# Two-layer modulated trunk with differential attention, gated convolution and gated feed-forward blocks

A Trainium2 kernel in Tile, and a series of changes to it. Each change is traced through the code, then its result is given.

The kernel carries eight transposed tiles `xt` through six blocks. Each block is a list of `Step` objects, and `run` issues them in order together with their splits, loads and delayed callbacks. Weights arrive by DMA in the eight `raw` slots, and ScalarE and VectorE split them into `wh` and `wl` units for three-product matmuls into PSUM. A start phase before `run` builds half 0 (columns 0 to 3) of the first norm's shift and scale: row `k` of `w_ada` is either multiplied on the PE by `start_row` or summed on VectorE by `start_macs`, and `box0["pe", 0]` says which. `start_row(0, None, ...)` adds the VectorE sum to the same PSUM banks, and `start_vectors` reads them. Dependencies between engines are tracked per tile and enforced by generated semaphores, and a tile's slot is released after its last access.

## The inputs

The reference program's inputs, by name, type and shape:

~~~text
x: float32 [1, 256, 1024]
c: float32 [1, 1024]
norm_g: float32 [2, 3, 1024]
w_ada: float32 [2, 1024, 9216]
b_ada: float32 [2, 9216]
ffn_wg: float32 [2, 2, 1024, 2816]
ffn_wu: float32 [2, 2, 1024, 2816]
ffn_wd: float32 [2, 2, 2816, 1024]
w_in_ab: float32 [1, 1024, 2048]
qk_norm_g: float32 [1, 2, 64]
lambda_q1: float32 [1, 64]
lambda_k1: float32 [1, 64]
lambda_q2: float32 [1, 64]
lambda_k2: float32 [1, 64]
subln_g: float32 [1, 128]
pool_w: float32 [1, 4, 128, 128]
pool_scale: float32 [1, 512]
w_out_ab: float32 [1, 1024, 1024]
w_in_c: float32 [1, 1024, 3072]
conv_w: float32 [1, 3, 1024]
w_out_c: float32 [1, 1024, 1024]
~~~

## The kernel

This version passes the check below. Parts that the changes do not touch are left out, as marked.

~~~python
import math
from contextlib import ExitStack
import concourse.bass as bass
import concourse.tile as tile
from concourse import mybir
from concourse.masks import make_identity
from concourse._compat import with_exitstack
F32 = mybir.dt.float32
F32R = mybir.dt.float32r
BF16 = mybir.dt.bfloat16
I32 = mybir.dt.int32
AF = mybir.ActivationFunctionType
ALU = mybir.AluOpType
AX = mybir.AxisListType
PSUM = bass.MemoryType.PSUM
ENG = mybir.EngineType
P = 128
D = 1024
T = 256
TX = T + 2
KT = D // P
DFF = 2816
NMOD = 9
EPS = 1e-6
HEADS = 4
QK = 64
LAM_INIT = 0.8 - 0.6 * math.exp(0.0)
NF = DFF // P
OWN = 14
DOWN = (8, 8, 6)
SLOT = 2048
UBUF = 5
RAW_UNITS = 10
WARM, WIDE = (11, 9, 14), (P, 64)
FETCH = 4
X1, X2 = 14, 12
LEADS = 14
FIRST = {3: range(0, 2), 4: range(2, 5), 5: range(5, 8)}
LHOLD = 5.0
PEROWS = (2, 4)
NEG = -1.0e30
ADAB, RAWB = 4, 8
RATE, LATENCY = 0.36e6, 2.0
COST, COST_MM, BURST = 0.6, 0.109, 2.0
LANDED = 8.0
DELAY = {"q": (2, 3), "o": (2, 1), "n": (3, 4, 2, 1), "w": (3, 4, 2, 1), "z": (1, 3)}
RTICK, MTICK = 0.0, (1.0, 0.6, 0.6, 0.6)
HOLD = (3.0, 0.0, 1.0, 1.0, 2.5, 0.5, 1.0, 1.0)
HOLD_ATT = (-0.3, -0.9, 2.5, 1.0, 2.5, 0.5, 1.0, 1.0)
LEAD = (12.0, 8.5, 8.5)
TURN = (2.5, 1.0)
TURNB = 1
ATT = (
    ("q00", 0), ("q01", 0), ("q02", 0), ("q03", 0),
    ("q10", 0), ("q11", 0), ("q12", 0), ("t00", 0),
    ("t01", 0), ("q13", 0), ("s0", 0), ("v0", 0),
    ("z0", 0), ("vt", 0), ("v1", 0), ("s1", 0),
    ("t10", 0), ("t11", 0), ("z1", 0), ("w0", 0),
    ("s2", 0), ("w1", 0), ("d0", 0), ("a0", 0),
    ("a1", 0), ("s3", 0), ("d1", 1.0), ("d2", 1.0),
    ("w2", 0), ("d3", 1.0), ("o0", 0), ("d4", 1.0),
    ("a2", 0), ("w3", 0), ("d5", 1.0), ("a3", 0),
    ("e0", 1.0), ("e1", 1.0), ("e2", 1.0), ("o1", 0),
    ("d6", 0), ("f0", 0), ("d7", 0), ("f1", 0),
    ("e3", 0), ("f2", 0), ("f3", 0),
)
PSUMS = ("q03", "q10", "q11", "q12")
SQB = 4
RATES = ((0, 0.8), (2, 1.2), (2, 0.95), (2, 0.75), (2, 0.8), (2, 0.8))
class Step:
    def __init__(self, pe, raw=None, post=None, lo=None, ticks=1.0, enter=None, cost=None, keep=0, native=False):
        self.pe, self.raw, self.post, self.lo, self.ticks, self.enter = pe, raw, post, lo, ticks, enter
        self.cost = (COST if raw is None else 24 * COST_MM) if cost is None else cost * COST_MM
        self.keep, self.hold, self.w, self.native = keep, 0.0, None, native
@with_exitstack
def trunk(ctx: ExitStack, tc: tile.TileContext, x, c, norm_g, w_ada, b_ada, ffn_wg, ffn_wu, ffn_wd,
# ... lines 77 to 79 left out
    const = ctx.enter_context(tc.tile_pool(name="const", bufs=1))
    rawp = ctx.enter_context(tc.tile_pool(name="rawp", bufs=RAWB))
    unitp = ctx.enter_context(tc.tile_pool(name="unitp", bufs=UBUF))
    hp = ctx.enter_context(tc.tile_pool(name="hp", bufs=1))
    scr = ctx.enter_context(tc.tile_pool(name="scr", bufs=2))
    adap = ctx.enter_context(tc.tile_pool(name="adap", bufs=ADAB))
    ps_u = ctx.enter_context(tc.tile_pool(name="ps_u", bufs=3, space=PSUM))
    ps_m = ctx.enter_context(tc.tile_pool(name="ps_m", bufs=1, space=PSUM))
    ps_a = ctx.enter_context(tc.tile_pool(name="ps_a", bufs=4, space=PSUM))
    ctx.enter_context(tc.manual_schedule(engines={ENG.PE, ENG.DVE, ENG.Activation, ENG.Pool, ENG.SP}))
    count = [0]
    def nm(s):
        count[0] += 1
        return f"{s}_{count[0]}"
    def banks2(tag):
        return [bank(ps_a, "acc") for _ in range(2)]
    def bank(pool, tag):
        if tag == "misc":
            pay()
        return pool.tile([P, 512], F32, name=nm(tag), tag=tag)
    stack = [None]
    def phase(name):
        if stack[0] is not None:
            stack[0].__exit__(None, None, None)
        stack[0] = tc.tile_pool(name=nm(name), bufs=1, reuse_waits="tile")
        return stack[0].__enter__()
    owed, background = [], []
    def pay():
        while owed:
            owed.pop(0)()
    rows = [None, const.tile([P, P], F32, name="rows1")]
    c_sb = const.tile([P, KT], F32, name="c_sb")
    nc.sync.dma_start(out=c_sb, in_=c[0].rearrange("(p k) -> p k", k=KT))
    cact = const.tile([P, KT], F32, name="cact")
    nc.scalar.activation(out=cact, in_=c_sb, func=AF.Silu)
    c2_sb = const.tile([P, 2 * KT], F32, name="c2_sb")
    cact2 = const.tile([P, 2 * KT], F32, name="cact2")
    ident = const.tile([P, P], F32, name="ident")
    make_identity(nc, ident)
    ones = const.tile([P, P], F32, name="ones")
    nc.gpsimd.memset(ones, 1.0)
    params = const.tile([P, 2 * P], F32, name="params")
    nb = NMOD * KT
    NOFF = nb
    BOFF = (0, P)
    COFF, PSOFF, SBOFF, QOFF = P + nb, P + nb + 24, P + nb + 28, P + nb + 29
    eps = const.tile([P, 1], F32, name="eps")
    nc.gpsimd.memset(eps, EPS)
    rtile = const.tile([P, TX], F32, name="rtile")
    nc.gpsimd.memset(rtile[:, T:TX], 1.0)
    xt = [const.tile([P, T], F32, name=f"xt{t}") for t in range(KT)]
# ... lines 131 to 137 left out
    GROUPS = [((0, 2), (0, 3)), ((0, 4),), ((0, 5),), ((0, 6), (0, 7)), ((0, 8), (1, 8))]
    GROUPS += [((1, i), (1, i + 1)) for i in range(0, 8, 2)]
    NEEDED = (0, 0, 1, 1, 2, 2, 3, 3, 4)
    def rows_of(group):
        return KT * len(group)
    def ada_steps(group):
        n = len(group)
        acc = adap.tile([P, D], F32, name=nm("acc"), tag="acc", bufs=1)
        for r in range(rows_of(group)):
# ... lines 147 to 150 left out
        raw = const.tile([P, n, KT], F32, name=nm("modr"))
        end = clock[0]
        for h in range(2):
# ... lines 154 to 158 left out
            def reduce(pt=pt, h=h):
                nc.vector.tensor_reduce(out=raw[:, :, 4 * h:4 * h + 4],
                                        in_=pt.rearrange("p (t g v) -> p v t g", t=4, v=n), axis=AX.X, op=ALU.add)
                for v, (layer, i) in enumerate(group):
                    if h:
                        m = mods[(layer, i)] = const.tile([P, KT], F32, name=nm("mod"))
                        b0 = BOFF[layer] + i * KT
                        nc.vector.tensor_tensor(out=m, in0=raw[:, v, :], in1=params[:, b0:b0 + KT], op=ALU.add)
            owed.append(reduce)
    clock, landed = [0.0], [0.0]
    fetched, pieces = [], [(group, r) for group in GROUPS for r in range(rows_of(group))]
    def transfer(words):
        landed[0] = max(landed[0], clock[0]) + words * P * 4 / RATE
        return landed[0] + LATENCY
    def fetch():
        while pieces and len(fetched) < ADAB:
            group, r = pieces.pop(0)
            layer, i = group[0]
            w = adap.tile([P, D], F32, name=nm("adaw"), tag="adaw")
            cols, k = slice(i * D, (i + len(group)) * D), rows_of(group)
            if len(group) == 1:
                src = w_ada[layer][:, cols].rearrange("(p r) n -> p r n", r=k)[:, r, :]
            elif layer == group[1][0]:
# ... lines 182 to 184 left out
            nc.sync.dma_start(out=w, in_=src)
            fetched.append((transfer(D), w))
    pace, due = [0.0, 0.0], [None]
    def advance():
# ... lines 189 to 203 left out
    def flush():
        while background and background[0][0] <= need[0]:
            advance()
        pay()
    need, cap = [0], [len(GROUPS)]
    def schedule(upto, rate, most=len(GROUPS)):
        def go():
            need[0], cap[0] = upto, most
            pace[:] = rate
        return go
    def scale_vec(layer, j):
        v = const.tile([P, KT], F32, name=nm("gsc"))
# ... lines 216 to 219 left out
    def gate_vec(layer, i, half):
        if not half:
            return mods[(layer, i)]
        h = const.tile([P, KT], F32, name=nm("hg"))
        nc.vector.tensor_scalar(out=h, in0=mods[(layer, i)], scalar1=0.5, scalar2=None, op0=ALU.mult)
        return h
    def load_raw(src, nk, ncol):
        t = rawp.tile([P, SLOT], F32, name=nm("raw"), tag="raw")
# ... lines 228 to 230 left out
    class Load:
        def __init__(self, src, nk, ncol):
            self.args, self.v = (src, nk, ncol), None
        def get(self):
            if self.v is None:
                self.v = load_raw(*self.args)
                transfer(self.args[1] * self.args[2])
            return self.v
        def part(self, pick):
            return Part(self, pick)
    class Part:
        def __init__(self, load, pick):
            self.load, self.pick = load, pick
        def __call__(self):
            return self.pick(self.load.get())
    def mm(ps, w, xs, start, stop, ks=None):
        wh, wl = w
        ks = range(len(xs)) if ks is None else ks
        n = 3 * len(ks)
        i = 0
        for k in ks:
            xh, xl = xs[k]
            for a, m in ((wh, xh), (wl, xh), (wh, xl)):
                nc.tensor.matmul(ps, lhsT=a[:, k, :], rhs=m, start=start and i == 0, stop=stop and i == n - 1,
                                 skip_group_check=True)
                i += 1
    def mm2(bank_, w, xs, start, stop, ks):
        wh, wl = w
        both = bank_.rearrange("p (a t) -> p a t", a=2)
        for i, k in enumerate(ks):
            x = xs[k]
            nc.tensor.matmul(both, lhsT=wh[:, i, :], rhs=x, start=start and i == 0, stop=False, skip_group_check=True)
            nc.tensor.matmul(bank_[:, 0:T], lhsT=wl[:, i, :], rhs=x[:, 0, :], start=False, stop=stop and i == len(ks) - 1,
                             skip_group_check=True)
    def split_act(tile_, src):
        hi, lo = tile_[:, 0, :], tile_[:, 1, :]
        nc.scalar.copy(hi, src)
        def low():
            nc.vector.tensor_tensor(out=lo, in0=src, in1=hi.bitcast(F32), op=ALU.subtract)
        return low
    def side_tile(side, t, width=TX):
        v = hp.tile([P, 2 * TX], F32R, name=nm("xp"), tag=f"p{side}{t}")
        return v[:, 0:2 * width].rearrange("p (a t) -> p a t", a=2)
    steps, splits, lead_loads = [], [], []
    done = [0, 0, 0]
    def add(step):
        steps.append(step)
        return step
    def shaped(t, r):
        v = t[:, 0:math.prod(r.shape[1:])]
        if len(r.shape) == 4:
            return v.rearrange("p (a s n) -> p a s n", a=r.shape[1], s=r.shape[2])
        return v.rearrange("p (a b) -> p a b", a=r.shape[1])
    live = [0]
    def split_high(until):
        while done[0] < len(splits) and splits[done[0]].at + splits[done[0]].hold <= until:
            s = splits[done[0]]
            if live[0] >= UBUF:
                break
            live[0] += 1
            r = s.raw()
            hi = unitp.tile([P, 1024], F32R, name=nm("wh"), tag="wh")
            nc.scalar.copy(shaped(hi, r), r)
            s.w = (r, hi)
            done[0] += 1
    def split_low(until, pool_until):
        while done[1] < done[0]:
            s = splits[done[1]]
            pool = s.lo == "pool"
            if s.at + s.hold > (pool_until if pool else until):
                break
            r, hi = s.w
            size = math.prod(r.shape[1:])
            lo = unitp.tile([P, 1024], F32R, name=nm("wl"), tag="wl")
            done[1] += 1
            eng = nc.gpsimd if pool else nc.vector
            eng.tensor_tensor(out=shaped(lo, r), in0=r, in1=shaped(hi, r).bitcast(F32), op=ALU.subtract)
            s.w = [v[:, 0:size].rearrange("p (a b) -> p a b", a=r.shape[1]) for v in (hi, lo)]
    def plan():
        t = 0.0
        for s in steps:
            s.at = t
            t += s.cost
            if s.raw is not None and not s.native:
                splits.append(s)
    def run():
        later, order, left, freed = {}, [], {}, {}
        for s in steps:
            if s.raw is not None:
                if s.raw.load not in left:
                    order.append(s.raw.load)
                    left[s.raw.load] = 0
                left[s.raw.load] += 1
        ahead = [0, 0]
        def loads():
            for d in splits[ahead[1]:done[1]]:
                left[d.raw.load] -= 1
            ahead[1] = done[1]
            while ahead[0] < len(order) and (ahead[0] < RAWB or left[order[ahead[0] - RAWB]] == 0):
                order[ahead[0]].get()
                ahead[0] += 1
        for i, s in enumerate(steps):
            clock[0] = s.at
            if s.enter is not None:
                s.enter()
            pay()
            split_high(s.at + LEAD[0])
            split_low(s.at + LEAD[1], s.at + LEAD[2])
            loads()
            for f in later.pop(i, ()):
                f()
            if s.native:
                s.pe(s.raw())
                left[s.raw.load] -= 1
            else:
                s.pe(s.w) if s.raw is not None else s.pe()
            if s.raw is not None and not s.native:
                freed[i + s.keep] = freed.get(i + s.keep, 0) + 1
            s.w = None
            live[0] -= freed.pop(i, 0)
            for delay, f in s.post() or () if s.post is not None else ():
                later.setdefault(i + delay, []).append(f)
            clock[0] += s.cost
            tick(s.ticks)
        for i in sorted(later):
            for f in later[i]:
                f()
    def rsqrt(v, w, pool):
        s = scr.tile([P, 16], I32, name=nm("rs_s"), tag="rs_t")[:, 0:w]
        y = scr.tile([P, 16], F32, name=nm("rs_y"), tag="rs_y")[:, 0:w]
        t = scr.tile([P, 16], F32, name=nm("rs_t"), tag="rs_t")[:, 0:w]
# ... lines 362 to 375 left out
    def mean_rsqrt(src, w, n, pool=False):
        v = scr.tile([P, 16], F32, name=nm("var"), tag="var")[:, 0:w]
# ... lines 378 to 382 left out
    class Norm:
        def __init__(self, layer, j, start=False):
            self.layer, self.j, self.start, self.side = layer, j, start, (3 * layer + j) % 2
            self.xs, self.hs = [None] * KT, [None] * KT
            self.gsc = self.s = None
            self.sums, self.pr, self.scaled, self.pending = [], None, {}, []
        def vectors(self):
            self.gsc, self.sh = scale_vec(self.layer, self.j), mods[(self.layer, 3 * self.j)]
        def prepare(self, d):
# ... lines 392 to 394 left out
            hi, lo = x[:, 0, :], x[:, 1, :]
            s2 = self.sh[:, d:d + 1].to_broadcast([P, 2])
            nc.scalar.copy(hi[:, T:TX], s2)
            nc.vector.tensor_tensor(out=lo[:, T:TX], in0=s2, in1=hi[:, T:TX].bitcast(F32), op=ALU.subtract)
            self.xs[d] = (hi, lo)
        def take(self, d, a, b):
# ... lines 401 to 403 left out
            def rest():
# ... lines 405 to 407 left out
                if self.s is None:
                    self.s = scr.tile([P, T], F32, name=nm("ssum"), tag="ssum", bufs=1)
# ... lines 410 to 412 left out
            def total():
                if d:
                    nc.vector.tensor_tensor(out=self.s, in0=b, in1=self.s, op=ALU.add)
            return rest, total
        def settle(self, d, g):
            hi, lo = self.xs[d]
            nc.scalar.activation(out=hi[:, 0:T], in_=xt[d], func=AF.Copy, scale=g)
            def rest():
                nc.vector.scalar_tensor_tensor(out=lo[:, 0:T], in0=xt[d], scalar=g,
                                               in1=hi[:, 0:T].bitcast(F32), op0=ALU.mult, op1=ALU.subtract)
                if self.s is None:
                    q = self.s = scr.tile([P, T], F32, name=nm("ssum"), tag="ssum", bufs=1)
                else:
                    q = scr.tile([P, T], F32, name=nm("sq"), tag="sq", bufs=SQB)
                nc.scalar.activation(out=q, in_=xt[d], func=AF.Square)
                squares.append(q)
            def total():
                if d:
                    nc.vector.tensor_tensor(out=self.s, in0=self.s, in1=squares[0], op=ALU.add)
# ... lines 432 to 456 left out
        def chain(self):
# ... lines 458 to 460 left out
            for i in range(2):
                yb = scr.tile([P, P], F32, name=nm("yb"), tag="yb")
# ... lines 463 to 469 left out
        def keep(self):
            (nc.scalar.copy if self.start else nc.vector.tensor_copy)(rtile[:, 0:T], self.pb[:, 0:T])
        def tile(self, t):
            g, s = self.gsc[:, t:t + 1], self.sh[:, t:t + 1]
            x = side_tile(1 - self.side, t)
            hi, lo = x[:, 0, 0:T], x[:, 1, 0:T]
            self.hs[t] = (hi, lo)
            if t in self.scaled:
                y = self.scaled.pop(t)
                h = scr.tile([P, T], F32, name=nm("nh"), tag="nx")
                nc.scalar.activation(out=hi, in_=y, func=AF.Identity, scale=g, bias=s)
                nc.vector.tensor_scalar(out=h, in0=y, scalar1=g, scalar2=s, op0=ALU.mult, op1=ALU.add)
                def low():
                    nc.vector.tensor_tensor(out=lo, in0=h, in1=hi.bitcast(F32), op=ALU.subtract)
                return low
            h = scr.tile([P, T], F32, name=nm("nh"), tag="nx")
            nc.vector.scalar_tensor_tensor(out=h, in0=xt[t], scalar=g, in1=rtile[:, 0:T], op0=ALU.mult, op1=ALU.mult)
            nc.scalar.activation(out=hi, in_=h, func=AF.Identity, bias=s)
            def low():
                nc.vector.scalar_tensor_tensor(out=lo, in0=h, scalar=s, in1=hi.bitcast(F32), op0=ALU.add, op1=ALU.subtract)
            return low
        def tiles(self, ts):
            return [(1, f) for f in [self.tile(t) for t in ts]]
        def raw_steps(self, raws, evac, ticks=0.0):
            n = len(raws)
            st = {}
            def value(i):
                t = scr.tile([P, TX], F32, name=nm("tx"), tag="tx")
# ... lines 498 to 507 left out
                def f(w):
                    new(i)
                    if i == 0:
                        st["w0"] = w
                        mm(st[0], w, self.xs, True, False, range(KT - 1))
                    elif i == 1:
                        mm(st[1], w, self.xs, True, False, range(4))
                        mm(st[0], st["w0"], self.xs, False, True, range(KT - 1, KT))
                        mm(st[1], w, self.xs, False, True, range(4, KT))
                        self.total()
                    elif i == 3:
                        mm(st[3], w, self.xs, True, False, range(4))
                        self.spread()
                        mm(st[3], w, self.xs, False, True, range(4, KT))
                    else:
                        mm(st[i], w, self.xs, True, True)
                return f
            def post(i):
                def f():
                    if i == 1:
                        self.chain()
                    if i < 3:
                        return ()
                    late = []
                    if i == 3:
                        self.keep()
                        late += [(1, f) for f in self.held]
                        for j in range(3):
                            late += value(j)
                    late += value(i)
                    if n < KT:
                        ts = range(2 * i - 6, 2 * i - 4)
                    else:
                        ts = {3: (0,), 4: (1, 2), 5: (3, 4), 6: (5, 6), 7: (7,)}.get(i, ())
                    late += self.tiles(ts)
                    return late
# ... lines 544 to 549 left out
    def finish(d, a, b, gate, target, apart=False):
        g = gate[:, d:d + 1]
        r = xt[d]
        if b is not None:
            u = scr.tile([P, T], F32, name=nm("u"), tag="nx")
# ... lines 555 to 573 left out
    def get_ready(target, ds):
        if isinstance(target, Norm):
            for d in ds:
                target.prepare(d)
    def major_steps(acts, piece, parts, gate, target, width=0, ticks=1.0, pairs=True):
        box = {}
        def paired(d):
            return pairs and not (d == KT - 1 and isinstance(target, Out))
        def products(d, b, w, xs, start, stop, ks):
            if paired(d):
                mm2(b, w, xs, start, stop, ks)
# ... lines 585 to 588 left out
        for d in range(KT):
            for i, (f0, n) in enumerate(zip(starts, parts)):
                final = i == len(parts) - 1
                def pe(w, d=d, i=i, f0=f0, n=n, final=final):
                    if i == 0:
                        box[d] = bank(ps_a, "acc")
# ... lines 595 to 615 left out
        def enter():
            flush()
            get_ready(target, [0])
        steps[k0 + len(parts) - 1].enter = enter
    def region(accs, d, dn):
        return [accs[e // 2][:, (e % 2) * T:(e % 2 + 1) * T] for e in range(d, d + dn)]
# ... lines 622 to 649 left out
    def ffn(layer, j, norm, target, enter=None):
# ... lines 651 to 672 left out
        def gate_out(f, v, bias=None):
            s = box["pool"].tile([P, T], F32, name=nm("sg"), tag="sg", bufs=4)
# ... lines 675 to 679 left out
        def up_out(f, v, bias=None):
# ... lines 681 to 686 left out
            if f < OWN:
                acts[f] = box["pool"].tile([P, 2, T], F32R, name=nm("a"), tag=f"a{f}")
# ... lines 689 to 692 left out
            def pe(w):
                box["pu"] = bank(ps_u, "pu")[:, 0:T]
                mm(box["pu"], w, norm.hs, True, True)
# ... lines 696 to 762 left out
    def attention(layer, norm, target, enter=None):
# ... lines 764 to 770 left out
        B = {}
        mix = [None] * 8
        heads = {}
        def begin():
# ... lines 775 to 777 left out
            B["us"] = ap.tile([P, 4, T], F32, name="us")
            B["mask"] = ap.tile([P, P], BF16, name="mask")
            B["identb"] = ap.tile([P, P], BF16, name="identb")
            B["rc"] = ap.tile([P, 4, 16], F32, name="rc")
            B["pw"] = ap.tile([P, 4, P], F32, name="pw")
            nc.sync.dma_start(out=B["pw"], in_=pool_w[0].rearrange("g c d -> c g d"))
            B["lam_in"] = ap.tile([P, 4, QK], F32, name="lam_in")
            for i, lv_ in enumerate((lambda_q1, lambda_k1, lambda_q2, lambda_k2)):
                nc.sync.dma_start(out=B["lam_in"][:, i, :], in_=lv_.to_broadcast([P, QK]))
        def small():
# ... lines 788 to 795 left out
            lp = ap.tile([P, 2, QK], F32, name="lp")
            ls = ap.tile([P, 2], F32, name="ls")
            lam = B["lam"] = ap.tile([P, 1], F32, name="lam")
# ... lines 799 to 801 left out
            sgv = B["sgv"] = ap.tile([P, 1], F32, name="sgv")
            nc.vector.tensor_scalar(out=sgv, in0=params[:, SBOFF:SBOFF + 1], scalar1=1.0 - LAM_INIT,
                                    scalar2=None, op0=ALU.mult)
            def rest():
                nc.vector.tensor_tensor(out=lam, in0=ls[:, 0:1], in1=ls[:, 1:2], op=ALU.subtract)
                nc.vector.tensor_scalar(out=lam, in0=lam, scalar1=LAM_INIT, scalar2=None, op0=ALU.add)
            return [(1, rest)]
        def evac(i, v, b):
            if i < 4:
                nc.scalar.activation(out=B["us"][:, i, :], in_=v, func=AF.Identity, bias=b)
            else:
                vt = B["ap"].tile([P, T], F32, name=nm("vt"), tag="o", bufs=2)
# ... lines 814 to 819 left out
        def go(old=steps[s0].enter):
            begin()
        steps[s0].enter = go
        def v_transpose():
            B["v"] = B["ap"].tile([P, 2, 512], F32, name="v", tag="v")
# ... lines 825 to 829 left out
        def v_copy():
            nc.scalar.copy(B["v"][:, :, 0:2 * P], B["pv"].rearrange("p (i n) -> p i n", i=2))
        def token_major(banks, w, k0, first, last, shared=False):
            wh, wl = w
            n = wh.shape[1]
# ... lines 835 to 842 left out
        def pool_sums(g):
            def f():
                ap, us = B["ap"], B["us"]
                s0_ = B["s1"] if g else us
                n, sh = 4 - g, 1 << g
                s1 = B["s1"] = ap.tile([P, n, T], F32, name=nm("ps"), tag="p" if g % 2 else "v", bufs=2 if g % 2 else 1)
                z = 0 if g == 0 else 1
                nc.vector.tensor_tensor(out=s1[:, :, sh:T], in0=s0_[:, z:, sh:T], in1=s0_[:, z:, 0:T - sh], op=ALU.add)
                nc.vector.tensor_copy(s1[:, :, 0:sh], s0_[:, z:, 0:sh])
                dv = ap.tile([P, T], F32, name=nm("dv"), tag=f"dv{g}")
                e = (2 << g) - 1
                nc.vector.scalar_tensor_tensor(out=dv[:, e:T], in0=s1[:, 0, e:T], scalar=1.0 / (2 << g), in1=us[:, g, e:T],
                                               op0=ALU.mult, op1=ALU.subtract)
                nc.vector.tensor_tensor(out=dv[:, 0:e], in0=s1[:, 0, 0:e], in1=B["rc"][:, g, 0:e], op=ALU.mult)
                nc.vector.tensor_tensor(out=dv[:, 0:e], in0=dv[:, 0:e], in1=us[:, g, 0:e], op=ALU.subtract)
                B.setdefault("dv", []).append(dv)
                return ()
# ... lines 860 to 872 left out
        def qk_step(e, u, **kw):
            def pick(v):
                return v.rearrange("p k (s n) -> p k s n", s=2)[:, :, :, e * 2 * P:(e + 1) * 2 * P]
# ... lines 876 to 879 left out
            def post():
# ... lines 881 to 883 left out
                for i in range(2):
                    sq = B["ap"].tile([P, 512], F32, name=nm("sqq"), tag="sqq", bufs=2)
                    nc.scalar.activation(out=sq, in_=B["qk", e][i], func=AF.Square)
                    sqs.append(sq)
                def late():
                    ss = scr.tile([P, 16], F32, name=nm("ss"), tag="ss")
# ... lines 890 to 893 left out
                    for i in range(2):
                        qn = B["ap"].tile([P, 512], F32, name=nm("qn"), tag="sqq", bufs=2)
# ... lines 896 to 902 left out
        def qk_turn(e, i):
# ... lines 904 to 908 left out
            def post():
                if i == 0:
                    B["qkt", e] = B["ap"].tile([P, 4, T], F32, name=nm("qk"), tag=f"qk{e}")
# ... lines 912 to 916 left out
        def scores(hd):
# ... lines 918 to 932 left out
            def post():
                p = B["ap"].tile([P, 2, 384], F32, name=nm("p"), tag="p", bufs=2)
                mx = scr.tile([P, 2, 2], F32, name=nm("mx"), tag="mx")
                sm = scr.tile([P, 2, 2], F32, name=nm("sm"), tag="sm")
# ... lines 937 to 954 left out
                def weights():
                    w = B["ap"].tile([P, 384], F32, name=nm("w"), tag="w", bufs=4)
# ... lines 957 to 960 left out
                    heads["w", hd] = w
                return [(DELAY["n"][hd], norms), (DELAY["w"][hd], weights)]
            return Step(pe, post=post, ticks=0)
        def w_turn(hd):
# ... lines 965 to 969 left out
            def post():
                wt = heads["wt", hd] = B["ap"].tile([P, 384], F32, name=nm("wt"), tag="sqq", bufs=2)
                nc.scalar.copy(wt, B["pt"][:, 0:384])
            return Step(pe, post=post, ticks=0)
        def attend(hd):
# ... lines 975 to 984 left out
            def post():
                e, h = hd // 2, hd % 2
                o = heads["o", hd] = B["ap"].tile([P, T], F32, name=nm("o"), tag="o", bufs=2)
                nc.scalar.copy(o, B["po"])
                if h == 0:
                    heads["ss", e] = scr.tile([P, 4], F32, name=nm("sso"), tag="sso")
                for i in range(2):
                    q = scr.tile([P, T], F32, name=nm("sq"), tag="sq", bufs=SQB)
# ... lines 993 to 996 left out
                def late():
                    y = mean_rsqrt(heads["ss", e], 4, P)
                    for g in range(2):
                        on = heads["on", 2 * e + g] = B["ap"].tile([P, T], F32, name=nm("on"), tag=f"dv{g}")
                        for i in range(2):
                            ts = slice(i * P, (i + 1) * P)
                            nc.vector.tensor_scalar(out=on[:, ts], in0=heads["o", 2 * e + g][:, ts],
                                                    scalar1=y[:, 2 * g + i:2 * g + i + 1], scalar2=None, op0=ALU.mult)
                return [(DELAY["o"][e], late)]
            return Step(pe, post=post, ticks=0)
        def o_turn(e):
# ... lines 1008 to 1019 left out
        def v_step(u):
            def pick(v):
                return v[:, 4 * u:4 * u + 4, :]
# ... lines 1023 to 1027 left out
            def post():
                if u:
                    for i in range(2):
                        nc.scalar.copy(B["v"][:, i, 2 * P:4 * P], B["vb"][i])
            return Step(pe, raw=Part(lv2, pick), post=post, ticks=0)
        def left(a, b):
            return lambda: [(1, f) for f in [norm.tile(t) for t in range(a, b)]]
# ... lines 1035 to 1044 left out
            def g():
                f()
                return ()
            return g
        box, N = {}, {}
        def down_parts(name, *args, **kw):
            k = len(steps)
            down_steps(box, *args, **kw)
            N.update((f"{name}{i}", d) for i, d in enumerate(steps[k:]))
            del steps[k:]
# ... lines 1055 to 1062 left out
        for h in range(4):
            N[f"s{h}"], N[f"w{h}"], N[f"a{h}"] = scores(h), w_turn(h), attend(h)
        N["vt"] = Step(v_transpose, post=quiet(v_copy), ticks=0)
        chained(N["q00"], left(6, 8))
        chained(N["q01"], small)
        for g, n in enumerate(PSUMS):
            chained(N[n], pool_sums(g))
        def cols(load, per, n):
            return lambda d: (Part(load[d // 4] if per == 1 else load,
                                   lambda v: v[:, :, (d % 4 if per == 1 else d) * P:(d % 4 + 1 if per == 1 else d + 2) * P]), n)
        down_parts("d", cols(lo_p, 1, 4), lambda: mix[4:8], True)
        down_parts("e", cols(lo_o[0], 2, 2), lambda: mix[0:2], False, dn=2)
        down_parts("f", cols(lo_o[1], 2, 2), lambda: mix[2:4], False, (lambda: gate_vec(layer, 5, False), target), dn=2)
        N["d6"].enter = flush
        chained(N["d6"], lambda: get_ready(target, range(4)))
        chained(N["d7"], lambda: get_ready(target, range(4, KT)))
        for n, ticks in ATT:
            N[n].ticks = ticks
            steps.append(N[n])
    def conv(layer, norm, target, enter=None):
        win = w_in_c[0]
        B = {}
        keep, ys = {}, [None] * KT
        def part(f0, m):
            ld = Load(win[:, f0 * P:(f0 + m) * P], KT, m * P)
            return [Part(ld, lambda v, f=f: v[:, :, f * P:(f + 1) * P]) for f in range(m)]
        rc, rb, rx = [sum((part(o + f, 2) for f in range(0, KT, 2)), []) for o in (KT, 0, 2 * KT)]
        def c_out(t, v, b=None):
            k = B["cp"].tile([P, T], F32, name=nm("kc"), tag=f"k{t}")
            if b is None:
                nc.scalar.copy(k, v)
            else:
                nc.scalar.activation(out=k, in_=v, func=AF.Identity, bias=b)
            keep["c", t] = k
        def plain(raw, out_, **kw):
            def pe(w):
                B["pu"] = bank(ps_u, "pu")[:, 0:T]
                mm(B["pu"], w, norm.hs, True, True)
            return add(Step(pe, raw=raw, post=lambda: out_(B["pu"]), **kw))
        def b_out(t):
            def f(pu, b=None):
                k = keep["b", t] = B["cp"].tile([P, T], F32, name=nm("kb"), tag="kb", bufs=2)
                if b is None:
                    nc.scalar.copy(k, pu)
                else:
                    nc.scalar.activation(out=k, in_=pu, func=AF.Identity, bias=b)
            return f
        def x_out(t):
            def f(pu, b=None):
                v = B["cp"].tile([P, T], F32, name=nm("cv"), tag="cv", bufs=2)
                y = B["cp"].tile([P, T], F32, name=nm("cy"), tag="cy", bufs=2)
                cw = [params[:, COFF + j * KT + t:COFF + j * KT + t + 1] for j in range(3)]
                if b is None:
                    nc.vector.tensor_tensor(out=v, in0=pu, in1=keep["c", t], op=ALU.mult)
                else:
                    nc.vector.scalar_tensor_tensor(out=v, in0=pu, scalar=b, in1=keep["c", t], op0=ALU.add, op1=ALU.mult)
                nc.vector.tensor_scalar(out=y, in0=v, scalar1=cw[2], scalar2=None, op0=ALU.mult)
                nc.vector.scalar_tensor_tensor(out=y[:, 1:T], in0=v[:, 0:T - 1], scalar=cw[1],
                                               in1=y[:, 1:T], op0=ALU.mult, op1=ALU.add)
                nc.vector.scalar_tensor_tensor(out=y[:, 2:T], in0=v[:, 0:T - 2], scalar=cw[0],
                                               in1=y[:, 2:T], op0=ALU.mult, op1=ALU.add)
                nc.vector.tensor_tensor(out=y, in0=y, in1=keep["b", t], op=ALU.mult)
                lows = []
                def high():
                    ys[t] = B["cp"].tile([P, 2, T], F32R, name=nm("a"), tag=f"y{t}")
                    lows.append(split_act(ys[t], y))
                return [(1, high), (2, lambda: lows[0]())]
            return f
        s0 = len(steps)
        n = KT
        norm.raw_steps(rc + [rb[0], rx[0]], lambda i, v, b: c_out(i, v, b) if i < n else (b_out(0), x_out(0))[i - n](v, b))
        def go():
            B["cp"] = phase("conv")
            if enter is not None:
                enter()
# ... lines 1138 to 1141 left out
        lds = [Load(w_out_c[0][:, 2 * h * P:2 * (h + 1) * P], KT, 2 * P) for h in range(4)]
        major_steps(lambda: ys, lambda d, i: Part(lds[d // 2], lambda v: v[:, :, (d % 2) * P:(d % 2 + 1) * P]), (KT,),
                    lambda: gate_vec(layer, 5, False), target, width=2, ticks=0, pairs=False)
    class Out:
        def __init__(self):
            self.ob = None
        def take(self, d):
            if self.ob is None:
                self.ob = [adap.tile([P, D], F32, name=nm("ob"), tag="adaw") for i in range(2)]
            box = {}
            def turn():
# ... lines 1153 to 1155 left out
                for i in range(2):
                    nc.scalar.copy(self.ob[i][:, d * P:(d + 1) * P], px[:, i * P:(i + 1) * P])
                if d in (3, 6):
                    a = {3: 0, 6: 4}[d]
# ... lines 1160 to 1163 left out
        def last(self, d, a, g):
# ... lines 1165 to 1168 left out
            for i in range(2):
                px = bank(ps_u, "pu")[:, 0:P]
                nc.tensor.transpose(out=px, in_=xt[d][:, i * P:(i + 1) * P], identity=ident)
                o = self.ob[i][:, d * P:(d + 1) * P]
                (nc.vector.tensor_copy if i else nc.scalar.copy)(o, px)
                (nc.scalar if i else nc.sync).dma_start(out=out[0, i * P:(i + 1) * P, d * P:(d + 1) * P], in_=o)
    n1, n2 = nb + 6 * KT, nb + 31
    norms = [Norm(0, 0, True), Norm(0, 1), Norm(0, 2), Norm(1, 0), Norm(1, 1), Norm(1, 2)]
    wa, box0, start_extra = [], {}, {}
    def start_row(h, k, ts=range(4)):
        if ("pt", h) not in box0:
            box0["pt", h] = [bank(ps_m, "misc")] if h else [bank(ps_a, "acc") for _ in range(2)]
            box0["n", h] = [0] * 2
        w, m = (wa[KT * h + k], cact[:, k:k + 1]) if k is not None else (box0["acc", h], ones[:, 0:1])
        pts, per = box0["pt", h], (4 if h else 2)
        for t in ts:
            b = t // per
            pt = pts[b].rearrange("p (j n) -> p j n", n=WIDE[h])
            for v in (1, 0):
                nc.tensor.matmul(pt[:, 2 * (t % per) + v, :], lhsT=w[:, 512 * v + t * P:512 * v + (t + 1) * P],
                                 rhs=m.to_broadcast([P, WIDE[h]]), start=box0["n", h][b] == 0,
                                 stop=k is None and v == 0 and t % per == per - 1, skip_group_check=True)
                box0["n", h][b] += 1
    def start_macs(h, ks):
        for k in ks:
            if k in box0.get(("pe", h), ()):
                continue
            first = ("acc", h) not in box0
            if first:
                box0["acc", h] = box0["pool"].tile([P, D], F32, name=nm("acc0"))
            acc, w = box0["acc", h], wa[KT * h + k]
            if first:
                nc.vector.tensor_scalar(out=acc, in0=w, scalar1=cact[:, k:k + 1], scalar2=None, op0=ALU.mult)
            else:
                nc.vector.scalar_tensor_tensor(out=acc, in0=w, scalar=cact[:, k:k + 1], in1=acc, op0=ALU.mult, op1=ALU.add)
    def start_vectors(h, b):
        norm = norms[0]
        if norm.gsc is None:
            norm.gsc = const.tile([P, KT], F32, name=nm("gsc"))
            mods.update(((0, i), const.tile([P, KT], F32, name=nm("mod"))) for i in range(2))
            norm.sh = mods[0, 0]
        per = 4 if h else 2
        t0 = 4 * h + per * b
        pt, ks = box0["pt", h][b].rearrange("p (t v n) -> p t v n", v=2, n=WIDE[h]), slice(t0, t0 + per)
        for v in (1, 0):
            nc.vector.tensor_tensor(out=mods[0, v][:, ks], in0=pt[:, 0:per, v, 0],
                                    in1=params[:, v * KT + t0:v * KT + t0 + per], op=ALU.add)
        g0 = NOFF + t0
        nc.vector.scalar_tensor_tensor(out=norm.gsc[:, ks], in0=mods[0, 1][:, ks], scalar=1.0,
                                       in1=params[:, g0:g0 + per], op0=ALU.add, op1=ALU.mult)
    def start_tiles(ts, lows=()):
        lows = list(lows)
        for t in ts:
            low = norms[0].tile(t)
            if lows:
                lows.pop(0)()
            lows.append(low)
        return lows
    def start_second():
        start_vectors(1, 0)
        for f in start_tiles(range(4, KT)):
            f()
        return ()
    ffn(0, 0, norms[0], norms[1], enter=schedule(0, RATES[0]))
    attention(0, norms[1], norms[2], schedule(1, RATES[1], 1))
    ffn(0, 1, norms[2], norms[3], enter=schedule(2, RATES[2]))
    ffn(1, 0, norms[3], norms[4], enter=schedule(3, RATES[3]))
    conv(1, norms[4], norms[5], enter=schedule(4, RATES[4]))
    ffn(1, 1, norms[5], Out(), enter=schedule(5, RATES[5]))
    background.extend((n, ada_steps(group)) for n, group in zip(NEEDED, GROUPS))
    plan()
    box0["pool"] = sp = phase("start")
    view = w_ada[0].rearrange("(p k) (v n) -> p k v n", k=KT, n=D)
    def load_ada(h):
        for k0 in range(0, KT, 2):
            t = rawp.tile([P, SLOT], F32, name=nm("raw"), tag="raw")
            v = t.rearrange("p (k v n) -> p k v n", k=2, v=2)
            for k in range(2):
                nc.sync.dma_start(out=v[:, k], in_=view[:, k0 + k, 0:2, 512 * h:512 * (h + 1)])
            wa.extend(t[:, k * D:(k + 1) * D] for k in range(2))
    rows[0] = sp.tile([P, P], F32, name="rows0")
# ... lines 1250 to 1258 left out
    def param_load(i):
        nc.gpsimd.dma_start(out=small_loads[i][0][0], in_=small_loads[i].pop(0)[1])
    def param_turn(i):
        n = (n1, n2)[i]
        pp = bank(ps_u, "pu")
        nc.tensor.transpose(out=pp[:, 0:n], in_=rows[i][0:n, :], identity=ident[0:n, 0:n])
        nc.scalar.copy(params[:, i * P:i * P + n], pp[:, 0:n])
        if i == 0:
            nc.scalar.activation(out=cact2, in_=c2_sb, func=AF.Silu)
    for _ in range(3):
        param_load(0)
    start_extra["params"] = [(X1 + i, lambda: param_load(1)) for i in range(5)] + [(X1 + X2, lambda: param_turn(1))]
    xr = []
    for i in range(2):
        xx = sp.tile([P, D], F32, name=nm("xin"))
        nc.sync.dma_start(out=xx, in_=x[0, i * P:(i + 1) * P, :])
        xr.append(xx)
    load_ada(0)
    half = len(lead_loads) // 2
    for ld in lead_loads[:half]:
        ld.get()
    load_ada(1)
    for ld in lead_loads[half:]:
        ld.get()
    norm = norms[0]
    box0["pe", 0] = PEROWS
    wu = bank(ps_m, "misc")
    def warm(n):
        for _ in range(n):
            nc.tensor.matmul(wu[:, 0:P], lhsT=ident, rhs=ident, start=True, stop=True)
    warm(WARM[0])
    norm.pr = sp.tile([P, 2], F32, name="ss0")
    junk = sp.tile([P, D], F32, name="sq0")
# ... lines 1292 to 1294 left out
    for t in range(KT):
        px = bank(ps_u, "pu")
        for i in range(2):
            nc.tensor.transpose(out=px[:, i * P:(i + 1) * P], in_=xr[i][:, t * P:(t + 1) * P], identity=ident)
        nc.scalar.copy(xt[t], px[:, 0:T])
    param_turn(0)
    norm.chain()
    warm(WARM[1])
    start_row(0, 2)
    norm.spread()
    nc.scalar.copy(rtile[:, 0:T], norm.pb[:, 0:T])
    start_macs(0, range(1, 4))
    for t in range(2):
        norm.scaled[t] = sp.tile([P, T], F32, name=nm("xs0"))
        nc.vector.tensor_tensor(out=norm.scaled[t], in0=xt[t], in1=rtile[:, 0:T], op=ALU.mult)
    start_macs(0, range(4, KT))
    start_row(0, 4)
    wu = bank(ps_u, "pu")
    warm(WARM[2])
    for b in range(2):
        start_row(0, None, range(2 * b, 2 * b + 2))
    split_high(LHOLD)
    start_vectors(0, 0)
    norm.whole = [sp.tile([P, T], F32, name=nm("h0")) for _ in range(4)]
    lows = []
    for b in range(2):
        if b:
            start_vectors(0, 1)
        for t in range(2 * b, 2 * b + 2):
# ... lines 1324 to 1326 left out
            else:
                h = scr.tile([P, T], F32, name=nm("nh"), tag="nx")
                nc.vector.scalar_tensor_tensor(out=h, in0=xt[t], scalar=g, in1=rtile[:, 0:T], op0=ALU.mult, op1=ALU.mult)
                nc.scalar.activation(out=w, in_=h, func=AF.Identity, bias=s)
            x = side_tile(1 - norm.side, t)
            hi, lo = norm.hs[t] = x[:, 0, 0:T], x[:, 1, 0:T]
            nc.scalar.copy(hi, w)
            lows.append(lambda lo=lo, w=w, hi=hi: nc.vector.tensor_tensor(out=lo, in0=w, in1=hi.bitcast(F32), op=ALU.subtract))
    for f in lows:
        f()
    split_low(LHOLD, LHOLD)
    landed[0] = LANDED
    run()
    stack[0].__exit__(None, None, None)
_INS = ['x', 'c', 'norm_g', 'w_ada', 'b_ada', 'ffn_wg', 'ffn_wu', 'ffn_wd', 'w_in_ab', 'qk_norm_g',
        'lambda_q1', 'lambda_k1', 'lambda_q2', 'lambda_k2', 'subln_g', 'pool_w', 'pool_scale',
        'w_out_ab', 'w_in_c', 'conv_w', 'w_out_c']
_OUTS = [((1, 256, 1024), 'float32')]
def kernel(**inputs):
# ... lines 1346 to 1352 left out
    for name in _INS:
        a = _np.ascontiguousarray(inputs[name])
        arrays[f"in_{name}_dram"] = a
        args.append(nc.dram_tensor(f"in_{name}_dram", a.shape, _mybir.dt.from_np(a.dtype), kind="ExternalInput").ap())
    for i, (shape, dtype) in enumerate(_OUTS):
        dt = _mybir.dt.from_np(_np.dtype(dtype))
        args.append(nc.dram_tensor(f"out_{i}_dram", shape, dt, kind="ExternalOutput").ap())
# ... lines 1360 to 1364 left out
~~~

## The check

Each version is built for the chip and then run in the instruction-level simulator with its race detector on. The run must end, and the outputs must be finite and agree with the reference within bounds. A version can fail by a data race (a PSUM bank conflict among them), a semaphore race, a deadlock, NaN or inf, wrong values, a read of memory that it has not written, or a refusal by the build. The simulator fills memory that was never written with NaN and refuses most reads of bytes that still belong to an earlier tile. Tile gives a tile its slot at its first write; tiles of one tag take their slots in the order in which the code first writes them, while other ready work may be reordered; a deadlock over slots is found when the kernel is built.

## Change 1, to the kernel above

This one passes the check and is taken as given; a later change starts from it.

~~~diff
--- before.py
+++ after.py
@@ -43,7 +43,7 @@
 RATE, LATENCY = 0.36e6, 2.0
 COST, COST_MM, BURST = 0.6, 0.109, 2.0
 LANDED = 8.0
-DELAY = {"q": (2, 3), "o": (2, 1), "n": (3, 4, 2, 1), "w": (3, 4, 2, 1), "z": (1, 3)}
+DELAY = {"q": (1, 3), "o": (2, 1), "n": (3, 4, 2, 1), "w": (3, 4, 2, 1), "z": (1, 3)}
 RTICK, MTICK = 0.0, (1.0, 0.6, 0.6, 0.6)
 HOLD = (3.0, 0.0, 1.0, 1.0, 2.5, 0.5, 1.0, 1.0)
 HOLD_ATT = (-0.3, -0.9, 2.5, 1.0, 2.5, 0.5, 1.0, 1.0)
@@ -54,19 +54,19 @@
     ("q00", 0), ("q01", 0), ("q02", 0), ("q03", 0),
     ("q10", 0), ("q11", 0), ("q12", 0), ("t00", 0),
     ("t01", 0), ("q13", 0), ("s0", 0), ("v0", 0),
-    ("z0", 0), ("vt", 0), ("v1", 0), ("s1", 0),
-    ("t10", 0), ("t11", 0), ("z1", 0), ("w0", 0),
-    ("s2", 0), ("w1", 0), ("d0", 0), ("a0", 0),
-    ("a1", 0), ("s3", 0), ("d1", 1.0), ("d2", 1.0),
+    ("z0", 0), ("vt", 0), ("v1", 0), ("z1", 1.0),
+    ("s1", 0), ("t10", 0), ("t11", 0), ("w0", 0),
+    ("d0", 1.0), ("s2", 1.0), ("w1", 0), ("a0", 0),
+    ("a1", 1.0), ("s3", 0), ("d1", 1.0), ("d2", 1.0),
     ("w2", 0), ("d3", 1.0), ("o0", 0), ("d4", 1.0),
     ("a2", 0), ("w3", 0), ("d5", 1.0), ("a3", 0),
-    ("e0", 1.0), ("e1", 1.0), ("e2", 1.0), ("o1", 0),
-    ("d6", 0), ("f0", 0), ("d7", 0), ("f1", 0),
+    ("e0", 1.0), ("e1", 1.0), ("e2", 1.0), ("d6", 0),
+    ("o1", 0), ("f0", 0), ("d7", 0), ("f1", 0),
     ("e3", 0), ("f2", 0), ("f3", 0),
 )
 PSUMS = ("q03", "q10", "q11", "q12")
 SQB = 4
-RATES = ((0, 0.8), (2, 1.2), (2, 0.95), (2, 0.75), (2, 0.8), (2, 0.8))
+RATES = ((0, 0.8), (0, 1.2), (2, 0.95), (2, 0.75), (2, 0.8), (2, 0.8))
 class Step:
     def __init__(self, pe, raw=None, post=None, lo=None, ticks=1.0, enter=None, cost=None, keep=0, native=False):
         self.pe, self.raw, self.post, self.lo, self.ticks, self.enter = pe, raw, post, lo, ticks, enter
~~~

## Change 2, on top of change 1

This one passes the check and is taken as given; some later changes start from it.

~~~diff
--- before.py
+++ after.py
@@ -31,13 +31,13 @@
 SLOT = 2048
 UBUF = 5
 RAW_UNITS = 10
-WARM, WIDE = (11, 9, 14), (P, 64)
+WARM, WIDE = (11, 9, 2), (P, 64)
 FETCH = 4
 X1, X2 = 14, 12
 LEADS = 14
-FIRST = {3: range(0, 2), 4: range(2, 5), 5: range(5, 8)}
+FIRST = {2: range(0, 2), 3: range(2, 4), 4: range(4, 6), 5: range(6, 8)}
 LHOLD = 5.0
-PEROWS = (2, 4)
+PEROWS = (2, 4, 6)
 NEG = -1.0e30
 ADAB, RAWB = 4, 8
 RATE, LATENCY = 0.36e6, 2.0
@@ -60,7 +60,7 @@
     ("a1", 1.0), ("s3", 0), ("d1", 1.0), ("d2", 1.0),
     ("w2", 0), ("d3", 1.0), ("o0", 0), ("d4", 1.0),
     ("a2", 0), ("w3", 0), ("d5", 1.0), ("a3", 0),
-    ("e0", 1.0), ("e1", 1.0), ("e2", 1.0), ("d6", 0),
+    ("e0", 0), ("e1", 1.0), ("e2", 1.0), ("d6", 0),
     ("o1", 0), ("f0", 0), ("d7", 0), ("f1", 0),
     ("e3", 0), ("f2", 0), ("f3", 0),
 )
@@ -1239,8 +1239,8 @@
     plan()
     box0["pool"] = sp = phase("start")
     view = w_ada[0].rearrange("(p k) (v n) -> p k v n", k=KT, n=D)
-    def load_ada(h):
-        for k0 in range(0, KT, 2):
+    def load_ada(h, ks=range(0, KT, 2)):
+        for k0 in ks:
             t = rawp.tile([P, SLOT], F32, name=nm("raw"), tag="raw")
             v = t.rearrange("p (k v n) -> p k v n", k=2, v=2)
             for k in range(2):
@@ -1275,11 +1275,10 @@
         xr.append(xx)
     load_ada(0)
     half = len(lead_loads) // 2
-    for ld in lead_loads[:half]:
-        ld.get()
-    load_ada(1)
-    for ld in lead_loads[half:]:
-        ld.get()
+    for n, ks in ((4, (0, 2)), (5, (4,)), (6, (6,)), (len(lead_loads), ())):
+        for ld in lead_loads[:n]:
+            ld.get()
+        load_ada(1, ks)
     norm = norms[0]
     box0["pe", 0] = PEROWS
     wu = bank(ps_m, "misc")
@@ -1309,11 +1308,11 @@
         nc.vector.tensor_tensor(out=norm.scaled[t], in0=xt[t], in1=rtile[:, 0:T], op=ALU.mult)
     start_macs(0, range(4, KT))
     start_row(0, 4)
+    start_row(0, 6)
     wu = bank(ps_u, "pu")
     warm(WARM[2])
     for b in range(2):
         start_row(0, None, range(2 * b, 2 * b + 2))
-    split_high(LHOLD)
     start_vectors(0, 0)
     norm.whole = [sp.tile([P, T], F32, name=nm("h0")) for _ in range(4)]
     lows = []
@@ -1330,11 +1329,15 @@
                 nc.scalar.activation(out=w, in_=h, func=AF.Identity, bias=s)
             x = side_tile(1 - norm.side, t)
             hi, lo = norm.hs[t] = x[:, 0, 0:T], x[:, 1, 0:T]
-            nc.scalar.copy(hi, w)
+            if t == 3:
+                split_high(LHOLD + 3.0)
+            lows.append(lambda hi=hi, w=w: nc.scalar.copy(hi, w))
             lows.append(lambda lo=lo, w=w, hi=hi: nc.vector.tensor_tensor(out=lo, in0=w, in1=hi.bitcast(F32), op=ALU.subtract))
-    for f in lows:
+    for f in lows[0::2]:
         f()
-    split_low(LHOLD, LHOLD)
+    split_low(LHOLD + 3.0, LHOLD + 3.0)
+    for f in lows[1::2]:
+        f()
     landed[0] = LANDED
     run()
     stack[0].__exit__(None, None, None)
~~~

## Change 3, on top of change 2

~~~diff
--- before.py
+++ after.py
@@ -1308,7 +1308,6 @@
         nc.vector.tensor_tensor(out=norm.scaled[t], in0=xt[t], in1=rtile[:, 0:T], op=ALU.mult)
     start_macs(0, range(4, KT))
     start_row(0, 4)
-    start_row(0, 6)
     wu = bank(ps_u, "pu")
     warm(WARM[2])
     for b in range(2):
~~~

The change removes the call `start_row(0, 6)` from the start phase and leaves `PEROWS` at `(2, 4, 6)`. Two things are to be checked: whether every row of half 0 reaches `box0["pt", 0]` exactly once, by `start_row` or through `box0["acc", 0]`, and whether the `raw` slot holding `wa[6]` and `wa[7]` is released in time for the load that takes it next.

`box0["pe", 0] = PEROWS` makes `start_macs` skip rows 2, 4 and 6 through `if k in box0.get(("pe", h), ()):`. `start_macs(0, range(4, KT))` then adds only rows 5 and 7 to `box0["acc", 0]`. The PE calls that name a row are now `start_row(0, 2)` and `start_row(0, 4)`, and `start_row(0, None, ...)` adds nothing but the accumulator. The product of `wa[6]` and `cact[:, 6:7]` reaches neither `box0["acc", 0]` nor `box0["pt", 0]`, so seven of the eight rows are summed.

`wa[6]` and `wa[7]` are the two halves of the fourth `load_ada(0)` tile. `wa[7]` is still read by `start_macs(0, range(4, KT))`, which waits for no later `raw` tile. One reader fewer cannot delay the release, so the next load in line gets its slot and nothing stalls.

`start_vectors` reads the short sum into `mods[0, 0]`, `mods[0, 1]` and `norm.gsc`, columns 0 to 3. The shift and scale of the first norm's tiles 0 to 3 lack one row, and every later layer works on finite but wrong values.

Verdict: it gives wrong values.

Result: the version gave wrong values.

~~~text
output 0 (1, 256, 1024): relative error 2.919e-01 (under 2e-2 is asked for); farthest at (0, 60, 794): -6.183875560760498 for 1.4201884269714355
~~~

## Change 4, on top of change 2

~~~diff
--- before.py
+++ after.py
@@ -1313,6 +1313,7 @@
     warm(WARM[2])
     for b in range(2):
         start_row(0, None, range(2 * b, 2 * b + 2))
+    split_high(LHOLD)
     start_vectors(0, 0)
     norm.whole = [sp.tile([P, T], F32, name=nm("h0")) for _ in range(4)]
     lows = []
@@ -1329,15 +1330,11 @@
                 nc.scalar.activation(out=w, in_=h, func=AF.Identity, bias=s)
             x = side_tile(1 - norm.side, t)
             hi, lo = norm.hs[t] = x[:, 0, 0:T], x[:, 1, 0:T]
-            if t == 3:
-                split_high(LHOLD + 3.0)
-            lows.append(lambda hi=hi, w=w: nc.scalar.copy(hi, w))
+            nc.scalar.copy(hi, w)
             lows.append(lambda lo=lo, w=w, hi=hi: nc.vector.tensor_tensor(out=lo, in0=w, in1=hi.bitcast(F32), op=ALU.subtract))
-    for f in lows[0::2]:
+    for f in lows:
         f()
-    split_low(LHOLD + 3.0, LHOLD + 3.0)
-    for f in lows[1::2]:
-        f()
+    split_low(LHOLD, LHOLD)
     landed[0] = LANDED
     run()
     stack[0].__exit__(None, None, None)
~~~

The change moves `split_high` back ahead of `start_vectors(0, 0)`, issues the `hi` copies inside the loop, and returns both split limits to `LHOLD`. Two things are to be checked: whether the `raw` slots awaited by the later `load_ada(1, ks)` tiles are released by splits ordered before `start_macs` reads those tiles, and whether each `hi` is written before its `lo` subtraction reads it.

`rawp` has `RAWB` slots, eight. `load_ada(0)` and `lead_loads[:4]` fill them. The two tiles of `(0, 2)`, the fifth lead load and the tile of `(4,)` need four releases, which the half-0 tiles give: `start_row` and `start_macs` read those above the moved `split_high`. Of the `load_ada(1, ks)` tiles, only that of `(6,)` waits for splits, behind the sixth lead load. Splits due between 5.0 and 8.0 now fall to `run`, whose first pass, at `s.at` 0, calls `split_high` with 12.0 and `split_low` with 8.5, ahead of `later`, `s.pe` and `s.post`. No unit is freed before that pass, so the `UBUF` limit of five is met alike. After that pass the same units are split as in the version before, and later passes are unchanged, so the splits still precede every `start_macs` that a step's work or callback brings on.

`nc.scalar.copy(hi, w)` is issued in the loop, after `w` is written. The subtraction goes into `lows`, one entry per tile with `lo`, `w` and `hi` bound as defaults, and `for f in lows:` runs all four after the loop. Each `hi` has its own `side_tile` tag, and its tracked write orders the VectorE read behind the ScalarE copy.

Verdict: it passes the check.

Result: the version passed the check.

## Change 5, to the kernel above

~~~diff
--- before.py
+++ after.py
@@ -35,9 +35,9 @@
 FETCH = 4
 X1, X2 = 14, 12
 LEADS = 14
-FIRST = {3: range(0, 2), 4: range(2, 5), 5: range(5, 8)}
+FIRST = {2: range(0, 2), 3: range(2, 4), 4: range(4, 5), 5: range(5, 7), 6: range(7, 8)}
 LHOLD = 5.0
-PEROWS = (2, 4)
+PEROWS = (2, 4, 6)
 NEG = -1.0e30
 ADAB, RAWB = 4, 8
 RATE, LATENCY = 0.36e6, 2.0
@@ -1239,8 +1239,8 @@
     plan()
     box0["pool"] = sp = phase("start")
     view = w_ada[0].rearrange("(p k) (v n) -> p k v n", k=KT, n=D)
-    def load_ada(h):
-        for k0 in range(0, KT, 2):
+    def load_ada(h, ks=range(0, KT, 2)):
+        for k0 in ks:
             t = rawp.tile([P, SLOT], F32, name=nm("raw"), tag="raw")
             v = t.rearrange("p (k v n) -> p k v n", k=2, v=2)
             for k in range(2):
@@ -1313,7 +1313,6 @@
     warm(WARM[2])
     for b in range(2):
         start_row(0, None, range(2 * b, 2 * b + 2))
-    split_high(LHOLD)
     start_vectors(0, 0)
     norm.whole = [sp.tile([P, T], F32, name=nm("h0")) for _ in range(4)]
     lows = []
~~~

The change respreads `FIRST` over entries 2 to 6, adds 6 to `PEROWS`, gives `load_ada` a default argument, and removes the early `split_high(LHOLD)`. Two things are to be checked: whether the first steps find their `wh` and `wl` tiles written by the splits inside `run`, and whether every row of half 0 is summed exactly once by `start_row` and `start_macs` together.

With `split_high(LHOLD)` gone, `done[0]` is 0 when `split_low(LHOLD, LHOLD)` runs, so its loop does nothing. The first pass of `run` stands at `s.at` 0 and calls `split_high` with 12.0 and `split_low` with 8.5, both ahead of `s.pe(s.w)`. The first unit to be split stands at 2.616 and has a hold of `LHOLD`, 5.0, so it is due at 7.616 and passes both limits, and its `wh` and `wl` are written before the matmuls read them. `load_ada(0)` and `load_ada(1)` still load the same four tiles each.

For half 0, `PEROWS` now names 2, 4 and 6, and `start_macs` skips all three. `start_macs(0, range(4, KT))` used to add row 6; now it adds only 5 and 7. The PE calls that name a row remain `start_row(0, 2)` and `start_row(0, 4)`. Row 6 enters neither `box0["acc", 0]` nor `box0["pt", 0]`.

`start_vectors` reads that sum before `run()` begins, and any `start_macs(0, ...)` call skips 6, so whatever reads `FIRST` cannot restore the row. The first norm's shift and scale are wrong for tiles 0 to 3, and the outputs with them.

Verdict: it gives wrong values.

Result: the version gave wrong values.

~~~text
output 0 (1, 256, 1024): relative error 3.882e-01 (under 2e-2 is asked for); farthest at (0, 198, 600): -3.813892364501953 for 4.80546760559082
~~~
